# A change to a kernel

A Trainium2 kernel in Tile. Each change is traced through the code before it is run; then its result is given, and at the end why.

## The inputs

From the reference program:

~~~python
D_MODEL = 1024
BATCH = 1
SEQ = 256
DEPTH = 2
N_BRANCH = 4
MIX_W = D_MODEL // N_BRANCH
HEAD_DIM = 64
CONV_A_K = 31
NA_HEADS = MIX_W // HEAD_DIM
NA_ROWS = 8
NA_COLS = 16
GRID_W = 64
DIL_HEADS = MIX_W // HEAD_DIM
DIL_PAIRS = ((128, 1), (512, 4), (2048, 16))
SWA_Q_HEADS = MIX_W // HEAD_DIM
SWA_KV_HEADS = SWA_Q_HEADS // 2
SWA_WINDOW = 128
Q_BLOCK = 128
ROPE_THETA = 500000.0
ROPE_DIMS = HEAD_DIM // 4
D_FF = 2816
FFN_CONV_K = 3
EPS = 1e-6
NEG_INF = -1e30
IN_SIZES = (
    N_BRANCH * D_MODEL,
    2 * MIX_W,
    3 * NA_HEADS * HEAD_DIM,
    3 * DIL_HEADS * HEAD_DIM,
    SWA_Q_HEADS * HEAD_DIM,
    2 * SWA_KV_HEADS * HEAD_DIM,
)
N_IN = sum(IN_SIZES)
IN_SPLITS = [int(s) for s in np.cumsum(IN_SIZES)[:-1]]
CTX_LEN = 256
N_MOD = 9
D_MIX = 1024
F_GROUPS = 4
F_GROUP_DIM = 64
F_W = F_GROUPS * F_GROUP_DIM
CONV_HEADS = 4
CONV_HEAD_DIM = 64
CONV_W = CONV_HEADS * CONV_HEAD_DIM
CONV_K = 3
MLA_HEADS = 8
QK_NOPE = 64
QK_ROPE = 32
V_DIM = 64
OFF_F = 0
def setup_inputs(seed=0):
    out = dict(first_inputs(seed))
    for name, value in second_inputs(seed + 1).items():
        if name != "x":
            out[name + "_2"] = value
    return out
def setup_inputs(seed=0):
    import zlib
    import numpy as np
    out = dict(_drawn_inputs(seed))
    spreads = {}
    factors = {'g_mix': 3.826,
     'gate_b': 8.0,
     'a_conv_b': 5.487,
     'a_ln_g': 4.441,
     'a_ln_b': 8.0,
     'na_qn': 8.0,
     'na_kn': 8.0,
     'na_rpb': 3.624,
     'dil_qn': 8.0,
     'dil_kn': 8.0,
     'swa_qn': 8.0,
     'swa_kn': 8.0,
     'swa_sink': 8.0,
     'g_ffn': 2.687,
     'ffn_conv_b': 5.36,
     'ctx_2': 5.291,
     'ffn1_norm_2': 8.0,
     'mix_norm_2': 7.998,
     'q_norm_2': 64.0,
     'w_uq_2': 2.941,
     'kv_norm_2': 64.0,
     'ffn2_norm_2': 64.0,
     'final_norm_2': 8.162}
    for name, (base, spread) in spreads.items():
        noise = np.random.default_rng([zlib.crc32(name.encode()), seed]).standard_normal(out[name].shape)
        drawn = base * np.exp(spread * noise) if base else spread * noise
        out[name] = __import__('jax').numpy.asarray(drawn.astype(out[name].dtype))
    for name, factor in factors.items():
        out[name] = (out[name] * factor).astype(out[name].dtype)
    return out
~~~

## The kernel

This version passes the check below. Parts that the changes do not touch are left out, as marked.

~~~python
import math
from contextlib import ExitStack
import numpy as np
import concourse.bass as bass
import concourse.tile as tile
from concourse import mybir
from concourse.masks import make_identity
F32 = mybir.dt.float32
F32R = mybir.dt.float32r
BF16 = mybir.dt.bfloat16
AF = mybir.ActivationFunctionType
ALU = mybir.AluOpType
AX = mybir.AxisListType
P = 128
D = 1024
KD = 8
T = 256
DFF = 2816
KF = DFF // P
HF = KF // 2
LAYERS = 2
NU = 2
CHUNKS = ((0, 8), (8, 15), (15, 22))
EPS = 1e-6
NEG = -1e30
ATT_SCALE = 96.0 ** -0.5
_C1 = {}
_C2 = {}
def _columns(table, widths):
    o = 0
    for name, n in widths:
        table[name] = (o, n)
        o += n
    return o
# ... lines 35 to 37 left out
NF = 176
# ... lines 39 to 41 left out
def _cols(v):
    return v.reshape(-1, P).T
def _wtiles(w, cols):
    k, n = w.shape
    return w.reshape(k // P, P, n // cols, cols).transpose(2, 1, 0, 3)
def _qk_gain(g, rope):
    a = np.array(g, np.float32)
    if rope:
        a[:16] = 1.0
    return np.concatenate([a, a])
# ... lines 52 to 67 left out
    def ups(wu):
        pairs = wu.reshape(LAYERS, D, 2, KF, P).transpose(0, 1, 3, 2, 4).reshape(LAYERS, D, 2 * DFF)
        return np.stack([_wtiles(pairs[l], P) for l in range(LAYERS)])
    def downs(wd):
        return wd.reshape(LAYERS, 2, HF, P, KD, P).transpose(0, 1, 4, 3, 2, 5)
    o["w1u"] = ups(f["w_up"])
    o["w1d"] = downs(f["w_down"])
    def downs2(wd):
        return wd.reshape(LAYERS, KF, P, KD, P).transpose(0, 3, 2, 1, 4)
# ... lines 77 to 97 left out
    def put(t, table, name, l, v):
        s, n = table[name]
        t[l, :, s:s + n] = v
# ... lines 101 to 170 left out
class Net:
    def __init__(self, tc, ctx, aps, out):
        self.tc, self.nc, self.ctx, self.a, self.out = tc, tc.nc, ctx, aps, out
        pool = lambda name, bufs=1, **kw: ctx.enter_context(tc.tile_pool(name=name, bufs=bufs, **kw))
        self.const = pool("const")
        self.big = pool("big")
        self.psum = pool("psum", 8, space=bass.MemoryType.PSUM)
        self.mods = []
        self.hold = -1
        self.p_second = None
        self.nid = 0
        self.phase = ""
        self.gt = {}
    def nm(self, s):
        self.nid += 1
        return f"{self.phase}{s}{self.nid}"
    def t(self, tag, shape, bufs, dt=F32, pool=None):
        return (pool or self.big).tile(shape, dt, tag=tag, bufs=bufs, name=self.nm(tag))
    def ps(self, tag="ps", bufs=4):
        return self.psum.tile([P, 512], F32, tag=tag, bufs=bufs, name=self.nm(tag))
    def psc(self):
        return self.ps("sc", 2)
    def ptp(self):
        return self.ps("tp", 2)
    def f1(self):
        return self.t("f1", [P, 256], 4)
    def nq(self):
        return self.t("nq", [P, 256], 2)
    def f2(self):
        if self.p_second:
            return self.t("f2", [P, 512], 3, pool=self.p_second)
        return self.t("f2", [P, 512], 4, pool=self.p_first)
    def r4(self, *shape, more=False):
        if more:
            x = self.t("r4b", [P, 1028], 8, F32R, pool=self.p_second)
        else:
            x = self.t("r4", [P, 1028], 15, F32R)
        n = 1
        for v in shape:
            n *= v
        x = x[:, :n]
        if shape:
            names = "abcd"[:len(shape)]
            x = x.rearrange(f"p ({' '.join(names)}) -> p {' '.join(names)}",
                            **{n: s for n, s in zip(names[1:], shape[1:])})
        return x
    def raw(self, src):
        a, b = src.shape[1:]
        x = self.t("raw", [P, 1024], 4)[:, :a * b].rearrange("p (a b) -> p a b", a=a)
        self.nc.sync.dma_start(x, src)
        return x
    def weights(self, src, raw=None):
        a, b = src.shape[1:]
        x = self.raw(src) if raw is None else raw
        hi = self.t("whi", [P, 1024], 4, F32R)[:, :a * b].rearrange("p (a b) -> p a b", a=a)
        lo = self.t("wlo", [P, 1024], 4, F32R)[:, :a * b].rearrange("p (a b) -> p a b", a=a)
        if self.hold == 0:
            with self.tc.issue_after(self.root[0].ins), self.tc.issue_after(self.root[1].ins):
                self.split = self.parts(hi, lo, x)[1]
        else:
            self.split = self.parts(hi, lo, x)[1]
        self.hold -= 1
        return hi, lo
    def weights_half(self, src):
        x = self.raw(src)
        w = self.t("wm", [P, D], 2, F32R).rearrange("p (h a b) -> p h a b", h=2, a=4)
        self.parts(w[:, 0], w[:, 1], x)
        return w[:, 0], w[:, 1]
    def parts(self, hi, lo, src):
        act = self.nc.scalar.copy(hi, src)
        return act, self.nc.vector.tensor_tensor(lo, src, hi, ALU.subtract)
    def mm3(self, ps, L, R, st, sp, skip=False):
        mm = self.nc.tensor.matmul
        mm(ps, L[0], R[0], start=st, stop=False, skip_group_check=skip)
        mm(ps, L[0], R[1], start=False, stop=False, skip_group_check=skip)
        mm(ps, L[1], R[0], start=False, stop=sp, skip_group_check=skip)
# ... lines 247 to 259 left out
    def norm_fin(self, st, w=256, f=1.0):
        nc = self.nc
        ps = self.ptp()[:, :w]
        nc.tensor.matmul(ps, self.ones, st["S"], start=True, stop=False)
        nc.tensor.matmul(ps, self.ones, st["q"], start=False, stop=True)
        return self.rsqrt(ps, w, f)
# ... lines 266 to 279 left out
    def setup(self):
        nc, c = self.nc, self.const
        self.ident = c.tile([P, P], F32, name="ident")
        make_identity(nc, self.ident)
        self.ones = c.tile([P, P], F32, name="ones")
        nc.vector.memset(self.ones, 1.0 / D)
        self.eps_sq = c.tile([P, 1], F32, name="eps_sq")
        nc.vector.memset(self.eps_sq, 1.0 / EPS ** 2)
        self.eps = c.tile([P, 1], F32, name="eps")
        nc.scalar.activation(self.eps, self.eps_sq, AF.Abs_reciprocal_sqrt)
        self.xs = c.tile([P, KD, T], F32, name="xs")
        gx = c.tile([P, 32], F32, name="gx")
# ... lines 292 to 322 left out
        self.M = [[[c.tile([P, 24], F32, name=f"M{l}{s}{i}") for i in range(3)] for s in range(2)] for l in range(LAYERS)]
        self.A, self.B, self.G = {}, {}, {}
    def setup_later(self):
# ... lines 326 to 329 left out
        self.pf = c.tile([P, LAYERS, NF], F32, name="pf")
        nc.sync.dma_start(self.pf, p1[:, :, 0:NF])
        self.p2 = c.tile([P, LAYERS, N2], F32, name="p2")
        nc.sync.dma_start(self.p2, self.a["p2"].rearrange("l p n -> p l n"))
        self.cond = c.tile([P, 2, D], F32, name="cond")
# ... lines 335 to 352 left out
    def ctx_root(self):
        st = {}
        for i in range(2):
            x = self.raw(self.a["cT"][:, 4 * i:4 * i + 4, :])
            for j in range(4):
                self.norm_add(st, 4 * i + j, KD, x[:, j, :])
        self.Rc = self.t("Rc", [P, T], 1, pool=self.const)
        self.nc.vector.tensor_copy(self.Rc, self.norm_fin(st))
    def warm(self, after):
        x = self.t("warm", [P, 1], 2, pool=self.const)
        with self.tc.issue_after(after.ins):
            self.nc.scalar.activation(x, self.eps_sq, AF.Abs_reciprocal_sqrt)
        self.eps = x
    def c1(self, l, name, i, n=1):
        o = _C1[name][0] + i
        return self.pf[:, l, o:o + n] if o < NF else self.p1[:, l, o - NF:o - NF + n]
    def c2(self, l, name, i, n=1):
        o, _ = _C2[name]
        return self.p2[:, l, o + i:o + i + n]
    def queue_mods(self):
        for l in range(LAYERS):
            for step in range(3):
                for j in range(24):
                    for s in range(1 if l == 1 and 24 * step + j >= 40 else 2):
                        self.mods.append((l, step, j, s))
    def mod_step(self, n, upto=(LAYERS,)):
        nc = self.nc
        with self.tc.issue_after(self.split.ins):
            while n and self.mods and self.mods[0] < upto:
                n -= 1
                l, step, j, s = self.mods.pop(0)
                if s == 0:
                    self.wm = self.t("wm", [P, D], 2)
                    nc.sync.dma_start(self.wm, self.a["wm"][l, 24 * step + j])
                junk = self.t("junk", [P, D], 1, BF16)
                nc.vector.scalar_tensor_tensor(junk, self.wm, 1.0, self.cond[:, s, :], ALU.mult, ALU.mult,
                                               accum_out=self.M[l][s][step][:, j:j + 1])
    def mod_in(self, l, step):
# ... lines 391 to 393 left out
        for s in range(2):
# ... lines 395 to 397 left out
            M = self.M[l][s][step]
            nc.vector.tensor_tensor(self.BB[:, :, s], M[:, 0:8], self.c2(l, "b_mod", 24 * step, 8), ALU.add)
            A = self.t("MA", [P, 8], 4, pool=self.p_second)
# ... lines 401 to 403 left out
    def mod_out(self, l, step):
        nc = self.nc
        self.mod_step(999, (l, step, 24))
        for s in range(2):
            if s == 1 and l == 1 and step >= 1:
                continue
            G = self.t("MG", [P, 8], 4, pool=self.p_second)
            nc.vector.tensor_tensor(G, self.M[l][s][step][:, 16:24], self.c2(l, "b_mod", 24 * step + 16, 8), ALU.add)
            if step != 1:
                nc.vector.tensor_scalar(G, G, 0.5, None, ALU.mult)
            self.G[s] = G
    def mod_gate(self, l, step, d):
        self.mod_step(999, (l, step, 17 + d))
        if d == 0:
            for s in range(2):
                self.G[s] = self.t("MG", [P, 8], 4, pool=self.p_second)
        for s in range(2):
            self.nc.vector.tensor_scalar(self.G[s][:, d:d + 1], self.M[l][s][step][:, 16 + d:17 + d],
                                         self.c2(l, "b_mod", 24 * step + 16 + d), 0.5, ALU.add, ALU.mult)
    def h1(self, gain, R):
        nc = self.nc
        for k in range(KD):
            if k % 2 == 0:
                pair = self.r4(2, 2, T)
            f = self.f1()
            nc.vector.scalar_tensor_tensor(f, self.xs[:, k, :], gain[:, k:k + 1], R, ALU.mult, ALU.mult)
            self.parts(pair[:, k % 2, 0, :], pair[:, k % 2, 1, :], f)
            yield pair[:, k % 2, 0, :], pair[:, k % 2, 1, :]
    def add_x(self, st, d, ps, f=1.0):
        last = self.nc.vector.scalar_tensor_tensor(self.xs[:, d, :], ps, f, self.xs[:, d, :], ALU.mult, ALU.add)
        self.norm_add(st, d, KD, self.xs[:, d, :])
        if self.gain is not None:
            self.gained(d)
        return last
    def gained(self, d):
        if d == 0:
            self.pre = []
        if d % 2 == 0:
            self.pair = self.r4(2, 2, T)
        hi, lo = self.pair[:, d % 2, 0, :], self.pair[:, d % 2, 1, :]
        g = self.gain[:, d:d + 1]
        self.nc.scalar.activation(hi, self.xs[:, d, :], AF.Copy, scale=g)
        self.nc.vector.scalar_tensor_tensor(lo, self.xs[:, d, :], g, hi, ALU.mult, ALU.subtract)
        self.pre.append((hi, lo))
    def mix1(self, l, R):
        nc, a = self.nc, self.a
        big = self.p_first
# ... lines 451 to 454 left out
        def rope_tables():
            if l == 0:
                self.rope1 = self.t("rope1", [P, 2, 2, 16], 1, pool=big)
                nc.sync.dma_start(self.rope1, a["rope1"])
            g16 = self.f2()[:, :448].rearrange("p (a b c) -> p a b c", a=2, b=14)
            nc.sync.dma_start(g16, a["g16"][l])
            for tt in range(2):
                for cs in range(2):
                    nc.vector.tensor_tensor(rt[:, tt, cs], g16[:, cs],
                                            self.rope1[:, tt, cs, :].unsqueeze(1).to_broadcast([P, 14, 16]), ALU.mult)
        self.phase = "qkv"
        QK = [[self.t("gt", [P, 4 * T], 4, pool=big)[:, :n].rearrange("p (a b) -> p a b", b=64) for n in (1024, 384)]
              for _ in range(2)]
        V = [self.t("V1", [P, 640], 2, pool=big) for _ in range(2)]
# ... lines 469 to 493 left out
        def to_heads(i):
            self.phase = "tr"
            ps = self.ptp()[:, :T]
            for tt in range(2):
                x = QK[tt][i // 8][:, 2 * (i % 8):2 * (i % 8) + 2, :].rearrange("p a b -> p (a b)")
                nc.tensor.transpose(ps[:, tt * P:tt * P + P], x, self.ident)
            g = self.c1(l, "qkg", i)
            hi, lo = pairs[i // 2][:, i % 2, 0, :], pairs[i // 2][:, i % 2, 1, :]
            nc.scalar.activation(hi, ps, AF.Copy, scale=g)
            nc.vector.scalar_tensor_tensor(lo, ps, g, hi, ALU.mult, ALU.subtract)
            qkT[i] = (hi, lo)
# ... lines 505 to 507 left out
        for c in range(4):
# ... lines 509 to 513 left out
            for q in range(4):
                W = first[q] if q < len(first) else self.weights(a["w1q"][l, c, q])
# ... lines 516 to 555 left out
        Y = {}
# ... lines 557 to 567 left out
        def work(k):
            if 0 <= k < len(heads):
                next(heads[k])
        def more(n):
            for _ in range(n):
                if fill:
                    fill.pop(0)()
                if conv:
                    with self.tc.issue_after(self.split.ins):
                        next(conv, None)
        for slot in range(len(heads) + 2):
# ... lines 579 to 594 left out
        for _ in conv:
# ... lines 596 to 614 left out
    def load_next(self):
        self.first = [self.weights(x) for x in self.next]
    def norm_end(self, st, cols=False):
        self.hold = 0
        R = self.norm_fin(st)
        if cols:
            root = self.root
            self.cols = self.token_root(st)
            self.root = root
        return R
    def token_root(self, st):
        nc = self.nc
        ps = self.ptp()[:, :2]
        for tt in range(2):
            c = slice(tt * P, tt * P + P)
            nc.tensor.matmul(ps[:, tt:tt + 1], st["S"][:, c], self.ones[:, 0:1], start=True, stop=False)
            nc.tensor.matmul(ps[:, tt:tt + 1], st["q"][:, c], self.ones[:, 0:1], start=False, stop=True)
        return self.rsqrt(ps, 2)
    def times(self, src, h, n=T, bank=None):
        W = src if isinstance(src, tuple) else self.weights(src)
        ps = (bank or self.ps)()[:, :n]
        for k in range(KD):
            self.mm3(ps, (W[0][:, k, :], W[1][:, k, :]), h[k], k == 0, k == KD - 1)
        return ps
# ... lines 639 to 655 left out
    def conv(self, l, us, Y):
# ... lines 657 to 687 left out
        R = self.rsqrt(ps, T, 4.0)
# ... lines 689 to 704 left out
    def heads1(self):
        yt = self.r4(2, 2, T)
        return [(yt[:, j, 0, :], yt[:, j, 1, :]) for j in range(2)], yt
    def attend1(self, l, kind, p, qkT, V, yt):
        nc = self.nc
        big = self.p_first
# ... lines 711 to 752 left out
        PT = self.t("r4", [P, 1028], 15)[:, :1024].rearrange("p (a b c) -> p a b c", a=2, b=2)
# ... lines 754 to 764 left out
        py = self.ptp()[:, :T]
# ... lines 766 to 773 left out
    def values(self, py, V, PT):
        n = len(V)
        for kt in range(n):
            for e in range(2):
                d = slice(64 * e, 64 * e + 64)
                self.nc.tensor.matmul(py[d, :], V[kt][:, d], PT[e][kt], start=kt == 0, stop=kt == n - 1)
    def gates(self, l, n, h):
        nc = self.nc
        def unit(d):
            self.phase = f"g{n}"
            if d % 4 == 0:
                self.gt[n, d // 4] = self.t("gt", [P, 4 * T], 4, pool=self.p_first).rearrange("p (a b) -> p a b", a=4)
            ps = self.times(self.a["w1g"][l, 8 * n + d], h)
            nc.scalar.activation(self.gt[n, d // 4][:, d % 4, :], ps, AF.Tanh, scale=0.5,
                                 bias=self.g["hb", l][:, 8 * n + d:8 * n + d + 1])
        return [lambda d=d: unit(d) for d in range(KD)]
    def branch(self, l, n, Y, mixed):
        nc = self.nc
        W = {}
        def unit(c, j):
# ... lines 794 to 805 left out
            else:
                tmp = self.f2().rearrange("p (a b) -> p a b", a=2)
                nc.vector.scalar_tensor_tensor(tmp, gt, 1.0, ps, ALU.add, ALU.mult)
                nc.vector.tensor_tensor(m, m, tmp, ALU.add)
        return [lambda c=c, j=j: unit(c, j) for c in range(2) for j in range(2)]
    def ffn1(self, l, R):
        nc, a = self.nc, self.a
# ... lines 813 to 816 left out
        W = self.weights(a["w1u"][l, 2])
# ... lines 818 to 820 left out
        for j in range(KF):
            if j % 2 == 0:
                pair = self.r4(2, 2, T)
            us = []
            for i in range(2):
                if j:
                    ps = self.times(W if 2 * j + i == 2 else a["w1u"][l, 2 * j + i], h)
                else:
                    ps = self.f1()
                    nc.vector.tensor_tensor(ps, first[i], R, ALU.mult)
                if l == 1 and j % 3 == 2 and i == 0:
                    self.mod_step(1, (0, 0, 16))
                c = KF * i + j
                u = self.f1()
                nc.scalar.activation(u, ps, AF.Identity, bias=self.c1(l, "fb", c), scale=self.c1(l, "fw", 44 + c))
                nc.vector.scalar_tensor_tensor(u[:, 1:T], ps[:, 0:T - 1], self.c1(l, "fw", c), u[:, 1:T],
                                               ALU.mult, ALU.add)
                nc.vector.scalar_tensor_tensor(u[:, 0:T - 1], ps[:, 1:T], self.c1(l, "fw", 88 + c), u[:, 0:T - 1],
                                               ALU.mult, ALU.add)
                us.append(u)
            s = self.f1()
            act = nc.scalar.activation(s, us[0], AF.Silu)
            if l == 0 and j == 8:
                with self.tc.issue_after(act.ins):
                    nc.scalar.activation(self.cond, self.cond, AF.Silu)
            nc.vector.tensor_tensor(s, s, us[1], ALU.mult)
            self.parts(pair[:, j % 2, 0, :], pair[:, j % 2, 1, :], s)
            g.append((pair[:, j % 2, 0, :], pair[:, j % 2, 1, :]))
        st = {}
        self.phase = "dn"
        for d in range(KD):
            if l == 1 and d == 5:
                self.mod_in(0, 0)
                for k in range(5):
                    self.ahead(0, k, 0)
            ps = self.ps()[:, :T]
            for half in range(2):
                for k0, k1 in ((0, 6), (6, 11)):
                    W = self.weights(a["w1d"][l, half, d, :, k0:k1, :])
                    if k0 == 0 and (l == 0 or d < 4):
                        self.mod_step(1, (0, 0, 16))
                    if l == 1 and d in (5, 6):
                        k = 4 * (d - 5) + 2 * half + (k0 > 0)
                        with self.tc.issue_after(self.split.ins):
                            self.ahead(1, k, 0)
                    for k in range(k0, k1):
                        kk = half * HF + k
                        self.mm3(ps, (W[0][:, k - k0, :], W[1][:, k - k0, :]), g[kk], kk == 0, kk == KF - 1)
            if d == KD - 1:
                self.load_next()
            self.add_x(st, d, ps)
            if l == 1 and d >= 5:
                self.ahead(0, d, 0)
            if d == 5:
                self.warm(st["sq"])
        return self.norm_end(st, l == 0)
    def h2(self, s, R, x, k):
        nc = self.nc
        X = (self.xs, self.cs)[s]
        c = slice(s * T, s * T + T)
        f = self.f1()
        nc.vector.scalar_tensor_tensor(f, X[:, k, :], self.A[s][:, k:k + 1], R, ALU.mult, ALU.mult)
        b = self.B[s][:, k:k + 1]
        nc.scalar.activation(x[:, 0, c], f, AF.Identity, bias=b)
        nc.vector.scalar_tensor_tensor(x[:, 1, c], f, b, x[:, 0, c], ALU.add, ALU.subtract)
    def streams(self, Rs, ss, xs, third):
        for s in ss:
            for k in range(KD):
                if k == 5 and s == 0:
                    W = self.weights(third)
                self.h2(s, Rs[s], xs[k], k)
        return W
    def ahead(self, s, d, n4):
        nc = self.nc
        if d == 0 and s == 0:
            self.pre2 = {}
        if d not in self.pre2:
            x = self.r4(1028, more=d >= n4)
            self.pre2[d] = [[x[:, o:o + n] for o in (b, b + n)] for b, n in ((0, T + 2), (516, T))]
        if s == 0:
            b = [y[:, T:T + 2] for y in self.pre2[d][0]]
            self.parts(b[0], b[1], self.BB[:, d, :])
        x = [y[:, 0:T] for y in self.pre2[d][s]]
        X = (self.xs, self.cs)[s][:, d, :]
        a = self.A[s][:, d:d + 1]
        nc.scalar.activation(x[0], X, AF.Copy, scale=a)
        nc.vector.scalar_tensor_tensor(x[1], X, a, x[0], ALU.mult, ALU.subtract)
    def firsts(self, ns, more=()):
        Ws = self.first + list(more)
        pairs = []
        for j in range(len(Ws) // 2):
            pss = [self.psc() if j % 2 else self.ps() for _ in range(2)]
            pc = self.ps() if ns == 2 else None
            pss = [x[:, 0:T + 2] for x in pss] + [pc[:, i * T:i * T + T] for i in range(2) if ns == 2]
            pairs.append(pss)
            W = [w if isinstance(w, tuple) else None for w in Ws[2 * j:2 * j + 2]]
            for s, i in [(s, i) for s in range(ns) for i in range(2)] if j == 0 else [(s, i) for i in range(2) for s in range(ns)]:
                if W[i] is None:
                    W[i] = self.weights(Ws[2 * j + i])
                for k in range(KD):
                    self.mm3(pss[2 * s + i], (W[i][0][:, k, :], W[i][1][:, k, :]), self.pre2[k][s], k == 0, k == KD - 1)
        return pairs
    def rooted(self, outs, pss, Rs):
        nc = self.nc
        b = self.t("bs", [P, 4], 2, pool=self.p_second)
        for i in range(2):
            nc.vector.tensor_copy(b[:, 2 * i:2 * i + 2], pss[i][:, T:T + 2])
        for s, R in enumerate(Rs):
            for i in range(2):
                nc.vector.tensor_tensor(outs[i][:, s * T:s * T + T], pss[2 * s + i][:, 0:T], R, ALU.mult)
        return b
    def first_two(self, h):
        W = self.first
        pss = [self.ps()[:, :T] for _ in W]
        for k in range(KD):
            for w, ps in zip(W, pss):
                self.mm3(ps, (w[0][:, k, :], w[1][:, k, :]), h[k], k == 0, k == KD - 1)
        return pss
    def gated_add(self, s, d, ps):
        X = (self.xs, self.cs)[s]
        return self.nc.vector.scalar_tensor_tensor(X[:, d, :], ps, self.G[s][:, d:d + 1], X[:, d, :],
                                                   ALU.mult, ALU.add)
    def sums(self, Rs, more):
        nc = self.nc
        X = (self.xs, self.cs)
        self.B7 = {n: [] for n in ("x1", "x2", "c2", "t1", "t2", "t3", "t4")}
        tiles = (self.r4(1024, more=m) for m in more)
        def h(out, s, k):
            nc.vector.scalar_tensor_tensor(out, X[s][:, k, :], self.A[s][:, k:k + 1], Rs[s], ALU.mult, ALU.mult)
            nc.scalar.activation(out, out, AF.Identity, bias=self.B[s][:, k:k + 1])
        def two(f, a, b):
            x = next(tiles).rearrange("p (a b) -> p a b", a=2)
            self.parts(x[:, 0], x[:, 1], f)
            self.B7[a].append((x[:, 0, :T], x[:, 1, :T]))
            self.B7[b].append((x[:, 0, T:], x[:, 1, T:]))
        for k in range(4):
            c1, t3 = self.f1(), self.f1()
            f, f1 = self.f2(), self.f2()
            h(c1, 1, k)
            h(f[:, T:], 1, k + 4)
            nc.vector.tensor_tensor(t3, f[:, T:], c1, ALU.subtract)
            h(f1[:, :T], 0, k)
            nc.vector.tensor_tensor(f1[:, T:], f1[:, :T], c1, ALU.subtract)
            two(f1, "x1", "t1")
            nc.vector.scalar_tensor_tensor(f[:, :T], f1[:, T:], -1.0, f[:, T:], ALU.mult, ALU.subtract)
            two(f, "t2", "c2")
            f1 = self.f2()
            h(f1[:, :T], 0, k + 4)
            nc.vector.scalar_tensor_tensor(f1[:, T:], f[:, :T], -1.0, f1[:, :T], ALU.mult, ALU.subtract)
            two(f1, "x2", "t4")
            if k % 2 == 0:
                y = next(tiles).rearrange("p (a b) -> p a b", a=4)
            o = 2 * (k % 2)
            self.parts(y[:, o], y[:, o + 1], t3)
            self.B7["t3"].append((y[:, o], y[:, o + 1]))
    def seven(self, gate, up):
        nc = self.nc
        r1, r2 = self.raw(gate), self.raw(up)
        h = slice(0, 4), slice(4, 8)
        s = self.t("es", [P, 1024], 2, pool=self.p_second).rearrange("p (a b) -> p a b", a=8)
        W = {}
        def split(x, a, b=None):
            n = x.shape[1]
            hi, lo = [self.t(t, [P, 1024], 4, F32R)[:, :n * P].rearrange("p (a b) -> p a b", a=n)
                      for t in ("whi", "wlo")]
            self.split = self.parts(hi, lo, x)[1]
            W[a] = hi[:, h[0]], lo[:, h[0]]
            if b:
                W[b] = hi[:, h[1]], lo[:, h[1]]
        add = lambda o, a, b: nc.vector.tensor_tensor(o, a, b, ALU.add)
        split(r1, "11", "12")
        nc.sync.dma_start(s[:, h[1]], up[:, h[0]])
        nc.gpsimd.dma_start(s[:, h[1]], up[:, h[1]], accum_op=ALU.add)
        nc.gpsimd.dma_start(r2[:, h[0]], gate[:, h[0]], accum_op=ALU.add)
        add(s[:, h[0]], s[:, h[1]], r1[:, h[0]])
        split(s, "s2", "s1")
        split(r2, "s3", "22")
        add(r1[:, h[1]], s[:, h[0]], r1[:, h[1]])
        split(r1[:, h[1]], "s4")
        return W
    def product(self, ps, W, B, st, sp):
        for k in range(4):
            self.mm3(ps, (W[0][:, k, :], W[1][:, k, :]), self.B7[B][k], st and k == 0, sp and k == 3, True)
    def begin(self, gate, up):
        nc = self.nc
        u = {"W": self.seven(gate, up)}
        W = u["W"]
        u["r1"] = r1 = self.ps()[:, :T]
        self.product(r1, W["11"], "x1", True, False)
        m1 = self.f1()
        nc.scalar.copy(m1, r1)
        r2 = self.ps()[:, :T]
        self.product(r2, W["12"], "x2", True, True)
        u["y"] = self.f2()
        nc.vector.tensor_tensor(u["y"][:, :T], m1, r2, ALU.add)
        nc.scalar.activation(u["y"][:, :T], u["y"][:, :T], AF.Silu)
        return u
    def middle(self, u, between):
        nc = self.nc
        W, r1 = u["W"], u["r1"]
        self.product(r1, W["s2"], "t2", False, False)
        u["u2"] = self.f1()
        nc.scalar.copy(u["u2"], r1)
        between()
        u["r3"] = r3 = self.psc()[:, :T]
        self.product(r3, W["s1"], "t1", True, False)
        self.product(r1, W["s3"], "t3", False, False)
        u["u3"] = self.f1()
        nc.scalar.copy(u["u3"], r1)
        nc.vector.tensor_tensor(u["u3"], u["u3"], r3, ALU.add)
    def ends(self, u, out):
        nc = self.nc
        W, r1, r3, y = u["W"], u["r1"], u["r3"], u["y"]
        def first():
            self.product(r1, W["22"], "t4", False, True)
            nc.vector.scalar_tensor_tensor(y[:, :T], r1, -1.0, y[:, :T], ALU.mult, ALU.mult)
        def second():
            self.product(r3, W["s4"], "c2", False, True)
            c = y[:, T:]
            nc.vector.tensor_tensor(c, u["u2"], r3, ALU.add)
            nc.scalar.activation(c, c, AF.Silu)
            nc.vector.scalar_tensor_tensor(c, u["u3"], -1.0, c, ALU.mult, ALU.mult)
            self.parts(out[0], out[1], y)
        return [first, second]
    def ffn2s(self, l, step, Rs, tmore, gmore, n4):
        nc, a = self.nc, self.a
        wu, wd = ("w2u1", "w2d1") if step == 0 else ("w2u2", "w2d2")
        X = (self.xs, self.cs)
        self.phase = "f"
        first = self.firsts(2, [a[wu][l, i] for i in range(2, 2 * NU)])
        self.phase = "t"
        self.sums(Rs, tmore)
        out = [{}, {}]
        Rs_in, Rs = Rs, []
        for n, (j0, j1) in enumerate(CHUNKS):
            g, todo = [], []
            self.phase = "up"
            for jj, j in enumerate(range(j0, j1)):
                if j < NU:
                    s, s2 = self.f2(), self.f2()
                    bs = self.rooted((s, s2), first[j], Rs_in)
                    for i in range(2):
                        c = slice(i * T, i * T + T)
                        nc.scalar.activation(s[:, c], s[:, c], AF.Silu, bias=bs[:, i:i + 1])
                        nc.vector.scalar_tensor_tensor(s[:, c], s2[:, c], bs[:, 2 + i:3 + i], s[:, c],
                                                       ALU.add, ALU.mult)
                    x = self.r4(2, 512, more=gmore(jj))
                    self.parts(x[:, 0], x[:, 1], s)
                    g.append((x[:, 0], x[:, 1]))
                    continue
                u = self.begin(a[wu][l, 2 * j], a[wu][l, 2 * j + 1])
                if n or jj >= 6:
                    self.mod_step(1)
                if todo:
                    todo.pop(0)()
                self.middle(u, todo.pop(0) if todo else lambda: None)
                x = self.r4(2, 512, more=gmore(jj))
                g.append((x[:, 0], x[:, 1]))
                todo = self.ends(u, g[-1])
            for f in todo:
                f()
            if n == 2:
                self.mod_in(*((l, 1) if step == 0 else (1, 0)))
            self.phase = "dn"
            for d in range(KD):
                ps = self.ps()
                W = self.weights(a[wd][l, d, :, j0:j1, :])
                if n == 0:
                    self.mod_gate(l, step, d)
                elif n == 1:
                    self.mod_step(2)
                elif d < 5:
                    self.mod_step(1)
                if n == 2 and d == KD - 1:
                    self.load_next()
                for ss in ([[0], [1]] if n == 2 and d == KD - 1 else [[0, 1]]):
                    c = slice(ss[0] * T, (ss[-1] + 1) * T)
                    for k in range(j1 - j0):
                        self.mm3(ps[:, c], (W[0][:, k, :], W[1][:, k, :]), [x[:, c] for x in g[k]],
                                 k == 0, k == j1 - j0 - 1)
                    for s in ss:
                        self.gated_add(s, d, ps[:, s * T:s * T + T])
                        if n == 2:
                            self.norm_add(out[s], d, KD, X[s][:, d, :])
                            self.ahead(s, d, n4)
                            if d == KD - 1:
                                Rs.append(self.norm_end(out[s]))
                if n == 2 and d == 5:
                    self.warm(out[0]["sq"])
        return Rs
    def ffn2(self, l, step, R, nh, ng):
        nc, a = self.nc, self.a
        wu, wd = "w2u2", "w2d2"
        nu = 3
        self.phase = "e"
        first = self.firsts(1, [a[wu][l, i] for i in range(2, 2 * nu)])
        xs = [self.r4(2, 512, more=k >= nh) for k in range(KD)]
        W = self.streams([R], (0,), xs, a[wu][l, 2 * nu])
        h = [(x[:, 0, :T], x[:, 1, :T]) for x in xs]
        out = {}
        for half in range(2):
            g = []
            for jj in range(HF):
                j = half * HF + jj
                if j >= nu:
                    pss = []
                    for i in range(2):
                        pss.append(self.times(W if 2 * j + i == 2 * nu else a[wu][l, 2 * j + i], h))
                        self.mod_step(1)
                s = self.f2()[:, :T]
                if j >= nu:
                    nc.scalar.activation(s, pss[0], AF.Silu)
                    nc.vector.tensor_tensor(s, s, pss[1], ALU.mult)
                else:
                    s2 = self.f2()[:, :T]
                    bs = self.rooted((s, s2), first[j], [R])
                    nc.scalar.activation(s, s, AF.Silu, bias=bs[:, 0:1])
                    nc.vector.scalar_tensor_tensor(s, s2, bs[:, 2:3], s, ALU.add, ALU.mult)
                x = self.r4(2, 512, more=jj >= ng)
                self.parts(x[:, 0, :T], x[:, 1, :T], s)
                g.append((x[:, 0, :T], x[:, 1, :T]))
            if half == 0:
                self.mod_out(l, step)
            for d in range(KD):
                ps = self.ps()[:, :T]
                Ws = []
                for k0, k1 in ((0, 6), (6, 11)):
                    Ws.append((k0, k1, self.weights(a[wd][l, d, :, half * HF + k0:half * HF + k1, :])))
                for k0, k1, W in Ws:
                    for k in range(k0, k1):
                        self.mm3(ps, (W[0][:, k - k0, :], W[1][:, k - k0, :]), g[k], k == 0, k == HF - 1)
                if half == 1 and d:
                    self.turn(d - 1)
                self.gated_add(0, d, ps)
                if half == 1:
                    self.norm_add(out, d, KD, self.xs[:, d, :])
                if half == 1 and d == 5:
                    self.warm(out["sq"])
        self.finish(out)
    def turn(self, d):
        nc = self.nc
        if d == 0:
            self.turned = [[self.ps() if hf else self.psc() for hf in range(2)] for _ in range(2)]
        f = self.f1()
        nc.scalar.activation(f, self.xs[:, d, :], AF.Copy, scale=self.g["fin", 0][:, d:d + 1])
        for tt in range(2):
            ps = self.turned[tt][d // 4]
            nc.tensor.transpose(ps[:, (d % 4) * P:(d % 4) * P + P], f[:, tt * P:tt * P + P], self.ident)
    def finish(self, st):
        nc = self.nc
        R = self.token_root(st)
# ... lines 1172 to 1181 left out
    def lat_sq(self, pss, w):
        st = {}
        for i, ps in enumerate(pss):
            self.norm_add(st, i, len(pss), ps, w)
        return st
    def lat(self, st, pss, g, w):
        nc = self.nc
        n = len(pss)
        R = self.norm_fin(st, w, KD / n)
        out = []
        for i in range(n):
            f = self.f2()[:, :w]
            nc.vector.scalar_tensor_tensor(f, pss[i], g[:, i:i + 1], R, ALU.mult, ALU.mult)
            x = self.r4(2, 512)
            self.parts(x[:, 0, :w], x[:, 1, :w], f)
            out.append((x[:, 0, :w], x[:, 1, :w]))
        return out
    def mix2(self, l, Rs):
        nc, a = self.nc, self.a
        big = self.p_second
        qs = 2 if l == 0 else 1
        NQ = qs * T
# ... lines 1204 to 1209 left out
        W = self.streams(Rs, (0, 1), xs, a["w2i"][l, 2])
        h = [(x[:, 0, :], x[:, 1, :]) for x in xs]
        def proj(c, widths):
            pss = []
            for i, n in enumerate(widths):
                pss.append(self.times(a["w2i"][l, 2 * c + i], [[x[:, :n] for x in y] for y in h], n))
                self.mod_step(1 if c < 4 else 2, (l, 2, 16))
            return pss
# ... lines 1218 to 1233 left out
        K = [self.r4(2, 512, more=True) for _ in range(2)]
# ... lines 1235 to 1240 left out
        F = []
# ... lines 1242 to 1249 left out
        for j in range(2):
# ... lines 1251 to 1258 left out
            for s in range(qs):
# ... lines 1260 to 1262 left out
                nc.vector.scalar_tensor_tensor(y[:, o:o + T - 1], u[:, o + 1:o + T], w(2), y[:, o:o + T - 1],
                                               ALU.mult, ALU.add)
            us.append(y)
        cvs = []
        for j, ps in enumerate(proj(6, (NQ, NQ))):
            nc.vector.tensor_tensor(us[j], us[j], ps, ALU.mult)
            x = self.r4(2, 512)
            self.parts(x[:, 0, :NQ], x[:, 1, :NQ], us[j])
            cvs.append((x[:, 0, :NQ], x[:, 1, :NQ]))
        FO = self.fourier(F, qs, dd, dn)
        self.phase = "v"
        Wv = self.weights(a["w2kv"][l, 1])
        V = []
        for tt in range(4):
# ... lines 1277 to 1280 left out
            if tt % 2 == 0:
                x = f32("r4", 15)
            V.append(x[:, 512 * (tt % 2):512 * (tt % 2) + 512])
            nc.scalar.copy(V[tt], ps)
        self.phase = "hd"
        PTs = {}
        att = [self.r4(2, 512, more=p < 2) for p in range(4)]
        Q = {}
        W = {}
        def head(hd):
# ... lines 1291 to 1298 left out
            x = K[e]
            self.parts(x[0:64, 0, :], x[0:64, 1, :], W["p"][64 * e:64 * e + 64, :])
            ps = self.ps()[:, :NQ]
            for k in range(3):
                c = slice(e * P, e * P + P)
                self.mm3(ps, (W["q"][0][:, k, c], W["q"][1][:, k, c]), qn[k], k == 0, k == 2)
            f = self.f2()[:, :NQ]
            nc.vector.tensor_tensor(f, ps, rope[:, 0, :NQ], ALU.mult)
            q = self.r4(2, 512, more=True)
            self.parts(q[:, 0, :NQ], q[:, 1, :NQ], f)
            Q[hd] = q
        self.mod_out(l, 1)
        M = FO + cvs + [(x[:, 0, :NQ], x[:, 1, :NQ]) for x in att]
        X = (self.xs, self.cs)
        def fill(d):
            self.phase = "wa"
            if not 0 <= d < KD:
                return
            W = self.weights_half(a["w2o"][l, d, :, 0:4])
            self.mod_step(1, (l, 2, 16))
            ps = self.ps()[:, :NQ]
            for k in range(4):
                self.mm3(ps, (W[0][:, k, :], W[1][:, k, :]), M[k], k == 0, k == 3)
            for s in range(qs):
                self.gated_add(s, d, ps[:, s * T:s * T + T])
        gx = [self.attend2(0, h, Q, K, V, att, PTs) for h in range(8)]
        gc = [self.attend2(1, h, Q, K, V, att, PTs) for h in range(8)] if qs == 2 else []
        def step(g, k):
            if 0 <= k < len(g):
                next(g[k])
        for slot in range(8 + 3):
            self.phase = "hd"
# ... lines 1331 to 1341 left out
        st = [{} for _ in range(qs)]
        Rs = []
        for d in range(KD):
            W = self.weights(a["w2o"][l, d, :, 4:8])
# ... lines 1346 to 1353 left out
            else:
                self.load_next()
                ps = self.ps()
                for s in range(qs):
# ... lines 1358 to 1362 left out
                    self.ahead(s, d, 2)
                    Rs.append(self.norm_end(st[s]))
            if d == 5:
                self.warm(st[0]["sq"])
        return Rs
    def dft(self):
        dd = self.t("es", [P, 1024], 2, F32R, pool=self.p_second)[:, :512].rearrange("p (a b) -> p a b", a=2)
        f = self.f1()
        self.nc.sync.dma_start(f, self.a["dft"][:, 0:256])
        self.parts(dd[:, 0], dd[:, 1], f)
        dn = [self.t("wm", [P, D], 2, F32R).rearrange("p (a b) -> p a b", a=2) for _ in range(2)]
        self.parts(dn[0], dn[1], self.raw(self.a["dft"][:, 256:1280].rearrange("p (a b) -> p a b", a=2)))
        return dd, dn
    def fourier(self, F, qs, dd, dn):
        Z = {}
# ... lines 1378 to 1404 left out
    def attend2(self, s, hd, Q, Ks, V, att, PTs):
        nc = self.nc
        big = self.p_second
# ... lines 1408 to 1439 left out
        if s == 0:
            PT = self.t("wlo" if e else "whi", [P, 1024], 4).rearrange("p (a b) -> p a b", a=4)
# ... lines 1442 to 1449 left out
        else:
            if e == 0:
                PTs["c"] = self.t("r4", [P, 1028], 15)[:, :1024].rearrange("p (a b c) -> p a b c", a=2, b=2)
            PT = PTs["c"][:, e]
            pt = self.ptp().rearrange("p (a b) -> p a b", a=2)
            for qt in range(2):
                for kt in range(nk):
                    nc.tensor.transpose(pt[:, kt, qt * P:qt * P + P], es[qt][:, kt * P:kt * P + P], self.ident)
            nc.scalar.copy(PT, pt)
        PTs[s, hd] = PT
        yield
        if e:
# ... lines 1462 to 1465 left out
            o = slice(s * T, s * T + T)
            self.parts(att[p][:, 0, o], att[p][:, 1, o], py)
        yield
    def run(self):
        self.body()
    def body(self):
# ... lines 1472 to 1474 left out
        with tc.tile_pool(name="first", bufs=1) as big:
            self.p_first = big
            st = {}
            for d in range(KD):
                self.norm_add(st, d, KD, self.xs[:, d, :])
            q0 = lambda l: [a["w1q"][l, 0, q] for q in range(2)]
            two = lambda w, l: [a[w][l, i] for i in range(2)]
            self.early = [self.weights(a["w1q"][0, 1, q]) for q in range(2)]
            R = self.norm_end(st, True)
            self.next = two("w1u", 0)
            R = self.mix1(0, R)
            self.next = q0(1)
            R = self.ffn1(0, R)
            self.next = two("w1u", 1)
            R = self.mix1(1, R)
        with tc.tile_pool(name="second", bufs=1) as big:
            self.p_second = big
            self.cs = big.tile([P, KD, T], F32, name="cs")
            nc.sync.dma_start(self.cs, a["cT"])
            self.next = two("w2u1", 0)
            R = self.ffn1(1, R)
            Rs = [R, self.Rc]
            for l in range(LAYERS):
                self.next = two("w2i", l)
                if l == 0:
                    Rs = self.ffn2s(l, 0, Rs, [False] * 14, lambda jj: jj > 0, 8)
                else:
                    Rs = self.ffn2s(l, 0, Rs, [i >= 7 for i in range(14)], lambda jj: jj == 0, 8)
                self.next = two("w2u2", l)
                Rs = self.mix2(l, Rs)
                if l == 0:
                    self.next = two("w2u1", 1)
                    Rs = self.ffn2s(l, 2, Rs, [False] * 14, lambda jj: True, 8)
                else:
                    self.next = None
                    self.ffn2(l, 2, Rs[0], 8, 7)
def build(arrays):
    import concourse.bacc as bacc
    nc = bacc.Bacc("TRN2", target_bir_lowering=False, num_devices=1)
    aps = {}
    for name, v in arrays.items():
        aps[name] = nc.dram_tensor(f"in_{name}", v.shape, mybir.dt.from_np(v.dtype), kind="ExternalInput").ap()
    out = nc.dram_tensor("out_y", (T, D), F32, kind="ExternalOutput").ap()
    with tile.TileContext(nc) as tc, ExitStack() as ctx:
        Net(tc, ctx, aps, out).run()
    return nc
def kernel(**inputs):
    from concourse.bass_utils import run_bass_kernel_spmd
    arrays = host_arrays(inputs)
    nc = build(arrays)
    r = run_bass_kernel_spmd(nc, [{f"in_{k}": v for k, v in arrays.items()}], core_ids=[0])
    y = r.results[0]["out_y"]
    return y[None]
~~~

## The check

Each version is built for the chip and then run in the instruction-level simulator with its race detector on. The run must end, and the outputs must be finite and agree with the reference within bounds. A version can fail by a data race, a semaphore race, a deadlock, NaN or inf, wrong values, a read of memory that it has not written, or a refusal by the build. The simulator fills memory that was never written with NaN and refuses most reads of bytes that still belong to an earlier tile. Tile gives a tile its slot at its first write; tiles of one tag take their slots in the order in which the code first writes them, while other ready work may be reordered; a deadlock over slots is found when the kernel is built. The race detector takes semaphore waits and drains, with what follows from them, as order. Queue order serves between TensorE's matmuls and transposes, except in the row-tile case below; on another engine it does not order a compute instruction's write after an earlier compute instruction's read, whatever the distance. It also counts as data races, when nothing orders them, two engines on one PSUM bank and 32-partition quadrant, reads included; two matmuls from different row tiles of one tiling mode into one bank and quadrant; and two Pool instructions in which different Q7 cores both read or both write the same 16 partitions, the cores being counted from each operand's start partition. A wait on an engine's compute instruction covers its earlier compute instructions. Most reads of SBUF or PSUM bytes last written under another tensor's name are refused, padding included.

## Change 1, to the kernel above

~~~diff
--- before.py
+++ after.py
@@ -19,7 +19,7 @@
 KF = DFF // P
 HF = KF // 2
 LAYERS = 2
-NU = 2
+NU = 3
 CHUNKS = ((0, 8), (8, 15), (15, 22))
 EPS = 1e-6
 NEG = -1e30
@@ -828,8 +828,8 @@
                 else:
                     ps = self.f1()
                     nc.vector.tensor_tensor(ps, first[i], R, ALU.mult)
-                if l == 1 and j % 3 == 2 and i == 0:
-                    self.mod_step(1, (0, 0, 16))
+                if i == 0 and (j % 2 if l == 1 else j > 9):
+                    self.mod_step(1, (0, 0, 24))
                 c = KF * i + j
                 u = self.f1()
                 nc.scalar.activation(u, ps, AF.Identity, bias=self.c1(l, "fb", c), scale=self.c1(l, "fw", 44 + c))
@@ -858,7 +858,7 @@
                 for k0, k1 in ((0, 6), (6, 11)):
                     W = self.weights(a["w1d"][l, half, d, :, k0:k1, :])
                     if k0 == 0 and (l == 0 or d < 4):
-                        self.mod_step(1, (0, 0, 16))
+                        self.mod_step(1, (0, 0, 24))
                     if l == 1 and d in (5, 6):
                         k = 4 * (d - 5) + 2 * half + (k0 > 0)
                         with self.tc.issue_after(self.split.ins):
@@ -945,34 +945,37 @@
         X = (self.xs, self.cs)
         self.B7 = {n: [] for n in ("x1", "x2", "c2", "t1", "t2", "t3", "t4")}
         tiles = (self.r4(1024, more=m) for m in more)
-        def h(out, s, k):
-            nc.vector.scalar_tensor_tensor(out, X[s][:, k, :], self.A[s][:, k:k + 1], Rs[s], ALU.mult, ALU.mult)
-            nc.scalar.activation(out, out, AF.Identity, bias=self.B[s][:, k:k + 1])
-        def two(f, a, b):
-            x = next(tiles).rearrange("p (a b) -> p a b", a=2)
+        def h(f, s, k):
+            for i in range(2):
+                nc.scalar.activation(f[:, i, :], X[s][:, k + i, :], AF.Copy, scale=self.A[s][:, k + i:k + i + 1])
+            nc.vector.tensor_tensor(f, f, Rs[s].unsqueeze(1).to_broadcast([P, 2, T]), ALU.mult)
+            for i in range(2):
+                nc.scalar.activation(f[:, i, :], f[:, i, :], AF.Identity, bias=self.B[s][:, k + i:k + i + 1])
+        def two(name, f):
+            x = next(tiles).rearrange("p (h a b) -> p h a b", h=2, a=2)
             self.parts(x[:, 0], x[:, 1], f)
-            self.B7[a].append((x[:, 0, :T], x[:, 1, :T]))
-            self.B7[b].append((x[:, 0, T:], x[:, 1, T:]))
-        for k in range(4):
-            c1, t3 = self.f1(), self.f1()
-            f, f1 = self.f2(), self.f2()
-            h(c1, 1, k)
-            h(f[:, T:], 1, k + 4)
-            nc.vector.tensor_tensor(t3, f[:, T:], c1, ALU.subtract)
-            h(f1[:, :T], 0, k)
-            nc.vector.tensor_tensor(f1[:, T:], f1[:, :T], c1, ALU.subtract)
-            two(f1, "x1", "t1")
-            nc.vector.scalar_tensor_tensor(f[:, :T], f1[:, T:], -1.0, f[:, T:], ALU.mult, ALU.subtract)
-            two(f, "t2", "c2")
-            f1 = self.f2()
-            h(f1[:, :T], 0, k + 4)
-            nc.vector.scalar_tensor_tensor(f1[:, T:], f[:, :T], -1.0, f1[:, :T], ALU.mult, ALU.subtract)
-            two(f1, "x2", "t4")
-            if k % 2 == 0:
-                y = next(tiles).rearrange("p (a b) -> p a b", a=4)
-            o = 2 * (k % 2)
-            self.parts(y[:, o], y[:, o + 1], t3)
-            self.B7["t3"].append((y[:, o], y[:, o + 1]))
+            self.B7[name] += [(x[:, 0, i, :], x[:, 1, i, :]) for i in range(2)]
+        xf = [self.t("wm", [P, D], 2).rearrange("p (a b) -> p a b", a=4) for _ in range(2)]
+        for k in (0, 2):
+            for i in range(2):
+                h(xf[i][:, k:k + 2], 0, 4 * i + k)
+                two(("x1", "x2")[i], xf[i][:, k:k + 2])
+        for k in (0, 2):
+            c = self.t("es", [P, 1024], 2, pool=self.p_second).rearrange("p (h a b) -> p h a b", h=2, a=2)
+            c1, c2 = c[:, 0], c[:, 1]
+            for i in range(2):
+                h(c[:, i], 1, 4 * i + k)
+            t = self.f2().rearrange("p (a b) -> p a b", a=2)
+            x1, x2 = [f[:, k:k + 2] for f in xf]
+            nc.vector.tensor_tensor(t, x1, c1, ALU.subtract)
+            two("t1", t)
+            nc.vector.scalar_tensor_tensor(t, t, -1.0, c2, ALU.mult, ALU.subtract)
+            two("t2", t)
+            nc.vector.tensor_tensor(c1, c2, c1, ALU.subtract)
+            two("t3", c1)
+            two("c2", c2)
+            nc.vector.scalar_tensor_tensor(c2, t, -1.0, x2, ALU.mult, ALU.subtract)
+            two("t4", c2)
     def seven(self, gate, up):
         nc = self.nc
         r1, r2 = self.raw(gate), self.raw(up)
@@ -1048,6 +1051,8 @@
         X = (self.xs, self.cs)
         self.phase = "f"
         first = self.firsts(2, [a[wu][l, i] for i in range(2, 2 * NU)])
+        if self.mods and self.mods[0][3]:
+            self.mod_step(1)
         self.phase = "t"
         self.sums(Rs, tmore)
         out = [{}, {}]
@@ -1069,8 +1074,7 @@
                     g.append((x[:, 0], x[:, 1]))
                     continue
                 u = self.begin(a[wu][l, 2 * j], a[wu][l, 2 * j + 1])
-                if n or jj >= 6:
-                    self.mod_step(1)
+                self.mod_step(1 + (n > 0 and jj % 2))
                 if todo:
                     todo.pop(0)()
                 self.middle(u, todo.pop(0) if todo else lambda: None)
@@ -1089,7 +1093,7 @@
                     self.mod_gate(l, step, d)
                 elif n == 1:
                     self.mod_step(2)
-                elif d < 5:
+                elif d < 6:
                     self.mod_step(1)
                 if n == 2 and d == KD - 1:
                     self.load_next()
@@ -1315,7 +1319,6 @@
             if not 0 <= d < KD:
                 return
             W = self.weights_half(a["w2o"][l, d, :, 0:4])
-            self.mod_step(1, (l, 2, 16))
             ps = self.ps()[:, :NQ]
             for k in range(4):
                 self.mm3(ps, (W[0][:, k, :], W[1][:, k, :]), M[k], k == 0, k == 3)
@@ -1504,7 +1507,7 @@
                 Rs = self.mix2(l, Rs)
                 if l == 0:
                     self.next = two("w2u1", 1)
-                    Rs = self.ffn2s(l, 2, Rs, [False] * 14, lambda jj: True, 8)
+                    Rs = self.ffn2s(l, 2, Rs, [i == 13 for i in range(14)], lambda jj: True, 8)
                 else:
                     self.next = None
                     self.ffn2(l, 2, Rs[0], 8, 7)
~~~

### Trace

1. The hunks in order.
 - `NU` 2 to 3: `firsts` opens three pairs (PSUM tags `ps`, `sc`), and three `rooted` groups follow.
 - `ffn1`, two hunks: `mod_step` is called at other `j`, bound 16 becomes 24 (tag `wm`, tiles `M`).
 - `sums`: rewritten with two `wm` tiles `xf`, two `es` tiles `c`, one `f2` per trip, and 14 `r4`/`r4b` tiles in a new order.
 - `ffn2s`: a `mod_step(1)` after `firsts` if an `s == 1` item is pending; other counts in the up loop; `d < 6` in the down loop.
 - `mix2` `fill`: one `mod_step` removed.
 - `body`: for `l == 0`, step 2, `tmore` becomes `[i == 13 for i in range(14)]`; `gmore` stays `lambda jj: True`.

2. `NU = 3`, PSUM. Pair 0 takes three `ps`, pair 1 two `sc` and one `ps`, pair 2 three `ps`: seven `ps` against 4 slots. Does pair 2 wait for ever? Tiles 5 to 7 need the slots of pair 0, which are released when `rooted(..., first[0], ...)` has read them. That VectorE work is written later, after `sums`, but needs only `Rs_in`, pair 0 and `f2` tiles. The `f2` order is t, t, s, s2 with 3 slots; s2 needs only the first t back, which `two("t1", t)`, `two("t2", t)` and the `t4` subtraction end. So pair 2 gets its slots if `sums` reaches those lines without pair 2. The four weights of pairs 1 and 2 plus the first two make six against 4 slots of `whi` and `wlo`; weights 5 and 6 need only pair 0's matmuls. No cycle here so far.

3. `sums`, values. `h` gives A*x, then times R, then plus B, over two channels `k + i`. `Rs[s].unsqueeze(1).to_broadcast([P, 2, T])` has the shape of `f`. The old formulas were t1 = x1 - c1, t2 = -t1 - c2, t3 = c2 - c1, t4 = -t2 - x2. The new lines write t = x1 - c1, then t = -t - c2, then c1 = c2 - c1, then c2 = -t - x2, each after `two` has traced a read of the old value; Tile orders these. `B7` lists gain channels 0, 1 at k = 0 and 2, 3 at k = 2. The values agree up to rounding.

4. `sums`, operands. All are SBUF, on ScalarE and VectorE, 128 partitions from 0. `c[:, 0]` is [P, 2, 256] of a 1024-wide `es`; `x[:, 0]` of an r4 view is [P, 2, 256]. Legal.

5. `wm` tag, 2 slots. `xf` takes both until the last `t4` subtraction. A pending `s == 1` item would hold `self.wm`; the added `if self.mods and self.mods[0][3]: self.mod_step(1)` reads it before `xf` is written. It is queued after the split of weight 6, which step 2 shows to need only pair 0. That closes it.

6. `mod_step` counts. Is any `M` column read early? `mod_gate` and `mod_out` catch up with `mod_step(999, ...)`; `mod_in` is partly left out. In `ffn1` at `l == 0`, `j > 9` comes after the Silu on `self.cond` traced at `j == 8`. `1 + (n > 0 and jj % 2)` is 1 or 2. Nothing is lost by the line removed from `fill`.

7. r4 and r4b, layer 0, step 0. `ahead` in `ffn1` uses `n4 = 0`, so 8 `pre2` tiles lie in `r4b` (8 slots). `sums` takes 14 of 15 `r4`; the g tile of jj = 0 takes the fifteenth. g tiles of jj = 1 to 7 need `r4b`, which comes free as pair 2's matmuls finish; those need only `rooted(0)`. Seven g tiles in 8 slots fit.

8. Layer 1, step 0. `ffn2s(0, 2)` calls `ahead` with `n4 = 8`, so 8 `pre2` are in `r4`. `tmore` puts 7 in `r4` (8 + 7 = 15) and 7 in `r4b`; `gmore` puts jj = 0 in `r4b` (8 of 8) and 7 g tiles in `r4` (7 + 7 = 14 once `pre2` is gone). It fits.

9. Layer 0, step 2, the altered call. `mix2` calls `ahead(s, d, 2)`: 2 `pre2` in `r4`, 6 in `r4b`. `sums` takes 13 in `r4` (2 + 13 = 15) and tile 13 in `r4b` (6 + 1 = 7). That avoids the wait of the fourteenth tile on `pre2`. What does it leave for g?
 - Tile 13 is the last `next(tiles)`: at k = 2 the order is t1 (9), t2 (10), t3 (11), c2 (12), t4 (13). It holds `B7["t4"][2]` and `[3]`.
 - `self.product(r1, W["22"], "t4", False, True)` reads it for every j from 3 to 21, so it lives until the up loop of the third chunk.
 - Chunk 0 is (0, 8): jj = 0 to 7, each `x = self.r4(2, 512, more=gmore(jj))` with `gmore` always True: eight `r4b` tiles.
 - `r4b` has 8 slots: `self.t("r4b", [P, 1028], 8, F32R, pool=self.p_second)`.

10. By hand once `pre2` has left: t4 tile in one slot, g[0] to g[6] in seven, all 8 used. g[7] is first written by `self.parts(out[0], out[1], y)` in `ends` for jj = 7 and needs a ninth slot. Can any holder leave?
 - g[0] to g[6] are read by every `d` of the chunk's down loop, `for k in range(j1 - j0)`, up to d = 7. Each d ends its sum on g[7], and `ps` has 4 slots, so the bank of d = 4 is not free until d = 0 has closed on g[7]. The last read of g[0] at d = 7 therefore comes after g[7] is written.
 - The t4 tile needs the products of chunks 1 and 2. Their g tiles are also `r4b` tiles written after g[7], since one tag is first written in code order; j = 21's product needs units whose work queues behind them.
 Each holder waits on g[7] and g[7] waits on a holder. Before the change, the `r4b` demand here was exactly 8, as all 14 sums tiles were in `r4`.

11. Is there a way round by reordering? The later `begin` calls draw `ps`, `f2` and `whi` slots, and chunk 0's down-loop `ps` tiles come before them in the tag's order; those of d = 4 onwards stall on g[7]. So no up unit of chunk 1 can open a bank, and the t4 tile's last read is never reached.

12. Ranking. The slot cycle of steps 9 to 11 is certain on every schedule and is found at the build. Nothing in steps 2 to 8 shows a refusal or a race ahead of it; the overcommitted `ps` tag of step 2 would have the same class if it failed. The forecast is a deadlock over `r4b` in `ffn2s(0, 2)`.

Verdict before the run: it deadlocks (chance of passing: 4 in 100).

### Result

The version deadlocked.

~~~text
DeadlockException: Deadlock detected!
Tile upes3195_18711 (needed by I-18716, InstDMACopy from kernel.py::995) is waiting for a slot of tag 'es' of pool 'second' (bufs=2); all of that tag's slots are held by upes3152_18471, upes3173_18575.
Tile dnwhi3124_18306 (needed by I-18308, InstTensorCopy from kernel.py::240) is waiting for a slot of tag 'whi' of pool 'big' (bufs=4); all of that tag's slots are held by dnwhi3102_18156, dnwhi3108_18193, dnwhi3112_18228, dnwhi3117_18265.
Tile upr4b3099_18122 (needed by I-18151, InstTensorCopy from kernel.py::240) is waiting for a slot of tag 'r4b' of pool 'second' (bufs=8); all of that tag's slots are held by tr4b2984_17436, upr4b2988_17452, upr4b2992_17468, upr4b2996_17484, upr4b3017_17590, upr4b3037_17722, upr4b3058_17856, upr4b3078_17988.
Tile upraw3150_18467 (needed by I-18468, InstDMACopy from kernel.py::220) is waiting for a slot of tag 'raw' of pool 'big' (bufs=4); all of that tag's slots are held by dnraw3123_18304, dnraw3130_18345, dnraw3137_18386, dnraw3144_18427.
Tile dnwm3140_18392 (needed by I-18393, InstDMACopy from kernel.py::386) is waiting for a slot of tag 'wm' of pool 'big' (bufs=2); all of that tag's slots are held by dnwm3126_18310, dnwm3133_18351.
If the tiles on a line above must be live at the same time, raise bufs= for their tag or give some of them another tag.
  line 1527, in kernel: nc = build(arrays)
  line 1521, in build: with tile.TileContext(nc) as tc, ExitStack() as ctx:
~~~

## Trying a fix

Steps 9 and 10 found this: upr4b3099 is g[7], and r4b's eight slots hold tr4b2984, the t4 tile, plus seven upr4b tiles. A repair must take one g tile off r4b; r4 has room once pre2 leaves, and tile 13's move stays.

~~~diff
--- before.py
+++ after.py
@@ -1508,5 +1508,5 @@
                 if l == 0:
                     self.next = two("w2u1", 1)
-                    Rs = self.ffn2s(l, 2, Rs, [i == 13 for i in range(14)], lambda jj: True, 8)
+                    Rs = self.ffn2s(l, 2, Rs, [i == 13 for i in range(14)], lambda jj: jj > 0, 8)
                 else:
                     self.next = None
~~~

Chunk 0 then needs the t4 tile and seven g tiles in r4b, exactly 8. In r4, 13 sums tiles and g[0] make 14 of 15, or 15 with the next chunk's g[0]. The first g[0] waits for one of two pre2 tiles, which pair 2 releases after rooted(0), without needing g[0]. The next eight pre2 tiles come after the sums tiles. Layer 1, which this deadlock hid, is the remaining risk. Chance of passing: 85 in 100.

The patched version passed the check.

The run confirms the count; the patched version was not run on a chip. The patch cures the fault for the check. All of change 1 stays; the patch alters one `gmore` that change 1 had left as it was, and g[0] of chunk 0 now waits in `r4` for a `pre2` tile. That two `pre2` tiles lie in `r4` is inferred: of the calls of `ahead` in `mix2` only one, in the branch with `self.load_next()`, is printed. "must take one g tile off r4b" is too strong: by the count a ninth `r4b` slot would also serve, if SBUF has room for it.

## Why change 1 failed

The rule, from the code and the message: a slot is freed only after its tile's last use, and tiles of one tag are first written in code order. A tile that outlives a chunk therefore counts beside all g tiles of that chunk under the same tag. In the passing kernel `[False] * 14` kept every `sums` tile of this call out of `r4b`, so the g tiles had all eight slots once `pre2` had left.

On a chip. The build stops while the instructions are being ordered, so no program exists and nothing reaches a chip.

The trace in hindsight. Steps 9 and 10 decided it.

Three side claims are false. Step 2: "needs only `Rs_in`, pair 0 and `f2` tiles". `rooted` also writes a `bs` tile, of a tag with two slots, by its first reads of pair 0. Step 3: "each after `two` has traced a read of the old value". No `two` reads the old value of `c1`; the `t1` subtraction reads it, which Tile orders as well. Step 5: "`xf` takes both until the last `t4` subtraction". `xf[0]` is last read by the `t1` subtraction at k = 2; only `xf[1]` lasts until `t4`.

Step 10 argued the stalled down loop through `ps`; the message shows it at `whi`, held by four down weights, and does not list `ps`. The result bears out step 11 that there is no way round: chunk 1 got as far as the first writes of two `es` tiles and then stalled. Step 2's seven `ps` tiles are not in the message, and the patched version passed with them. Step 6 leaned partly on `mod_in`, which is partly left out.

To carry over. When a change moves a long-lived tile to another pool tag, add it to the largest set of tiles under that tag that must be live together while it lives, here the eight g tiles of chunk 0, and compare the sum with the tag's `bufs`.
